# A change to a kernel

A Trainium2 kernel in Tile. Each change is traced through the code before it is run; then its result is given, and at the end why.

## The inputs

From the reference program:

~~~python
D_MODEL = 1024
BATCH = 1
SEQ = 256
DEPTH = 2
GRID_W = 64
CTX_LEN = 256
NA_HEADS = 8
NA_HEAD_DIM = 64
NA_KH = 8
NA_KW = 16
NA_W = NA_HEADS * NA_HEAD_DIM
MLA_HEADS = 8
MLA_NOPE = 64
MLA_ROPE = 32
MLA_V = 64
MLA_Q_LORA = 256
MLA_KV_LORA = 128
MLA_OUT_W = MLA_HEADS * MLA_V
ROPE_THETA = 10000.0
Q_BLOCK = 128
MIX_W = NA_W + MLA_OUT_W
IN_COLS = 3 * NA_W + MLA_Q_LORA + MLA_KV_LORA + MLA_ROPE
SPLITS = [NA_W, 2 * NA_W, 3 * NA_W, 3 * NA_W + MLA_Q_LORA, 3 * NA_W + MLA_Q_LORA + MLA_KV_LORA]
POOL_WINDOWS = (2, 4, 8, 16)
POOL_GROUPS = len(POOL_WINDOWS)
POOL_GROUP = D_MODEL // POOL_GROUPS
FFN_DIM = 2816
N_EXPERTS = 8
TOP_K = 2
EXPERT_DIM = 3584
N_ATTN_LAYERS = (DEPTH + 1) // 2
N_POOL_LAYERS = DEPTH // 2
DEEPNORM_ALPHA = (2 * DEPTH) ** 0.25
DEEPNORM_BETA = (8 * DEPTH) ** -0.25
LN_EPS = 1e-5
RMS_EPS = 1e-6
kernel_name = 'hybrid_na_mla_pool_moe_trunk'
_drawn_inputs = setup_inputs
def setup_inputs(seed: int = 0) -> dict:
    key = jax.random.key(seed)
    ks = iter(jax.random.split(key, 40))
    def nrm(shape, scale):
        return jax.random.normal(next(ks), shape, jnp.float32) * scale
    D = D_MODEL
    beta = DEEPNORM_BETA
    return {
        'x': nrm((BATCH, SEQ, D), 1.0),
        'c': nrm((BATCH, D), 1.0),
        'ctx': nrm((BATCH, CTX_LEN, D), 1.0),
        'c_ctx': nrm((D,), 1.0),
        'mod_w': nrm((DEPTH, D, 6 * D), D ** -0.5),
        'mod_b': nrm((DEPTH, 6 * D), 0.02),
        'ln1_g': 1.0 + nrm((DEPTH, D), 0.02),
        'ln1_b': nrm((DEPTH, D), 0.02),
        'ln2_g': 1.0 + nrm((DEPTH, D), 0.02),
        'ln2_b': nrm((DEPTH, D), 0.02),
        'attn_w_in': nrm((N_ATTN_LAYERS, D, IN_COLS), D ** -0.5),
        'na_rel_bias': nrm((N_ATTN_LAYERS, NA_HEADS, 2 * NA_KH - 1, 2 * NA_KW - 1), 0.5),
        'mla_q_norm': 1.0 + nrm((N_ATTN_LAYERS, MLA_Q_LORA), 0.02),
        'mla_w_q_up': nrm((N_ATTN_LAYERS, MLA_Q_LORA, MLA_HEADS * (MLA_NOPE + MLA_ROPE)), MLA_Q_LORA ** -0.5),
        'mla_kv_norm': 1.0 + nrm((N_ATTN_LAYERS, MLA_KV_LORA), 0.02),
        'mla_w_kv_up': nrm((N_ATTN_LAYERS, MLA_KV_LORA, MLA_HEADS * (MLA_NOPE + MLA_V)), MLA_KV_LORA ** -0.5),
        'attn_w_out': nrm((N_ATTN_LAYERS, MIX_W, D), MIX_W ** -0.5 * beta),
        'ffn_w_gate': nrm((N_ATTN_LAYERS, D, FFN_DIM), D ** -0.5),
        'ffn_w_up': nrm((N_ATTN_LAYERS, D, FFN_DIM), D ** -0.5),
        'ffn_w_down': nrm((N_ATTN_LAYERS, FFN_DIM, D), FFN_DIM ** -0.5 * beta),
        'pool_w': nrm((N_POOL_LAYERS, POOL_GROUPS, POOL_GROUP, POOL_GROUP), POOL_GROUP ** -0.5 * beta),
        'pool_scale': 1.0 + nrm((N_POOL_LAYERS, D), 0.02),
        'moe_router': nrm((N_POOL_LAYERS, D, N_EXPERTS), D ** -0.5),
        'moe_w_gate': nrm((N_POOL_LAYERS, N_EXPERTS, D, EXPERT_DIM), D ** -0.5),
        'moe_w_up': nrm((N_POOL_LAYERS, N_EXPERTS, D, EXPERT_DIM), D ** -0.5),
        'moe_w_down': nrm((N_POOL_LAYERS, N_EXPERTS, EXPERT_DIM, D), EXPERT_DIM ** -0.5 * beta),
    }
def setup_inputs(seed=0):
    import zlib
    import numpy as np
    out = dict(_drawn_inputs(seed))
    spreads = {}
    factors = {'na_rel_bias': 4.786, 'mla_q_norm': 8.0, 'mla_kv_norm': 8.0, 'pool_scale': 23.898}
    for name, (base, spread) in spreads.items():
        noise = np.random.default_rng([zlib.crc32(name.encode()), seed]).standard_normal(out[name].shape)
        drawn = base * np.exp(spread * noise) if base else spread * noise
        out[name] = __import__('jax').numpy.asarray(drawn.astype(out[name].dtype))
    for name, factor in factors.items():
        out[name] = (out[name] * factor).astype(out[name].dtype)
    return out
~~~

## The kernel

This version passes the check below. Parts that the changes do not touch are left out, as marked.

~~~python
from contextlib import ExitStack
import numpy as np
import concourse.bass as bass
import concourse.tile as tile
from concourse import mybir
F32 = mybir.dt.float32
F32R = mybir.dt.float32r
I32 = mybir.dt.int32
AF = mybir.ActivationFunctionType
OP = mybir.AluOpType
AX = mybir.AxisListType
PSUM = bass.MemoryType.PSUM
SP = mybir.EngineType.SP
PE = mybir.EngineType.PE
P = 128
D = 1024
KB = D // P
S = 256
# ... lines 19 to 78 left out
        self.tiles, self.m = tiles, m
# ... lines 80 to 83 left out
class Trunk:
    def __init__(self, tc, I, out, dbg=None):
        self.tc, self.nc, self.I, self.out, self.dbg = tc, tc.nc, I, out, dbg or {}
# ... lines 87 to 90 left out
        return self.psp.tile([P, 512], F32, name=name, bufs=1 if name == "o" else 3)
    def acc(self):
        return self.psa.tile([P, 512], F32, name="acc")
# ... lines 94 to 97 left out
        return pool.tile([P, 2048], F32, name="wt")
# ... lines 99 to 106 left out
    def rsqrt(self, v, n):
# ... lines 108 to 112 left out
        V.tensor_scalar(y.bitcast(I32), i, -1.0, float(0x5f3759df), op0=OP.mult, op1=OP.add)
        for _ in range(3):
            V.tensor_mul(t, y, y)
            V.scalar_tensor_tensor(t, t, -0.5, v, op0=OP.mult, op1=OP.mult)
            V.scalar_tensor_tensor(y, t, 1.5, y, op0=OP.add, op1=OP.mult)
        return y
    def split(self, hi, lo, src, eng=None):
        nc = self.nc
        nc.scalar.copy(hi, src)
        return (eng or nc.vector).tensor_sub(lo, src, hi.bitcast(F32))
    def mm3(self, out, lh, ll, rh, rl, start, stop):
        nc = self.nc
        nc.tensor.matmul(out, lh, rh, start=start, stop=False, skip_group_check=True)
        nc.tensor.matmul(out, lh, rl, start=False, stop=False, skip_group_check=True)
        return nc.tensor.matmul(out, ll, rh, start=False, stop=stop, skip_group_check=True)
    def transposes(self, dst, srcs, copy, pool=None):
        nc = self.nc
        t = (pool or self.ps)()
        for j, s in enumerate(srcs):
            nc.tensor.transpose(t[0:s.shape[1], j * P:(j + 1) * P], s, self.ident)
        copy(dst, t)
    def new_stats(self):
        return self.sm.tile([P, NT, 2], F32, name="bmv")
    def rstd(self, mv):
# ... lines 137 to 141 left out
        V.scalar_tensor_tensor(nb, mv[:, :, 0], -1.0, r, op0=OP.mult, op1=OP.mult)
# ... lines 143 to 150 left out
    def build(self):
        tc, nc, I = self.tc, self.nc, self.I
        with ExitStack() as st:
# ... lines 154 to 167 left out
            self.ident = cst[:, C_ID:C_ID + P]
# ... lines 169 to 176 left out
    def columns(self, dst, vecs):
        n = dst.shape[1]
        row = self.const.tile([n, P], F32, name=f"row{n}")
        at = 0
# ... lines 181 to 185 left out
        self.nc.tensor.transpose(t[:, 0:n], row, self.ident[0:n, 0:n])
        self.nc.vector.tensor_copy(dst, t[:, 0:n])
    def vectors(self):
        nc, I = self.nc, self.I
# ... lines 190 to 199 left out
        nc, I = self.nc, self.I
# ... lines 201 to 211 left out
    def mod_tile(self, w):
# ... lines 213 to 215 left out
        raw = self.mp.tile([P, 512], F32, name="raw")
        nc.scalar.copy(raw, t)
        return raw
    def mod_sums(self, t, w):
        for k in range(8):
            q = k % 4
            self.nc.tensor.matmul(t[q * 32:q * 32 + 32], self.cS[:, k], w[k], start=(k < 4), stop=(k >= 4),
                                  skip_group_check=True)
    def mod_cols(self, raw, dst, bias):
        nc = self.nc
        t = self.ps()
        for j in range(4):
            nc.tensor.matmul(t[:, 2 * j:2 * j + 2], raw[:, j * P:(j + 1) * P], self.cst[:, C_SELT:C_SELT + 2],
                             start=(j == 0), stop=True, skip_group_check=True)
        nc.vector.tensor_add(dst, t[:, 0:8].rearrange("p (j v) -> p j v", v=2), bias[:, :, None].to_broadcast([P, 4, 2]))
    def mod_issue(self, layer, n, finish, pool=None, on_pe=False):
        nc, I = self.nc, self.I
# ... lines 233 to 236 left out
        acc = None if on_pe else self.mp.tile([P, 512], F32, name="raw")
        job = self.mod_parts(w, mb, acc, finish)
# ... lines 239 to 242 left out
    def mod_parts(self, w, mb, acc, finish):
        nc = self.nc
        if acc is None:
            t = self.ps()
            self.mod_sums(t, w)
            acc = self.mp.tile([P, 512], F32, name="raw")
            nc.vector.tensor_add(acc, t, mb)
            yield
            finish(acc, None, self.four)
            return
        for k in range(8):
            nc.vector.scalar_tensor_tensor(acc, w[k], self.ccol[:, k:k + 1], mb if k == 0 else acc, op0=OP.mult, op1=OP.add)
            if k % 2:
                yield
        finish(acc, self.mod_bank, self.ones)
# ... lines 258 to 266 left out
    def sum_rows(self, dst):
        def finish(acc, bank, rows):
            nc = self.nc
            t = self.ps(bank)
            nc.tensor.matmul(t, rows, acc, start=True, stop=True)
            nc.scalar.copy(dst, t)
        return finish
    def sum_cols(self, dst):
        def finish(acc, bank, rows):
            nc = self.nc
            t = self.ps(bank)
            for j in range(4):
                nc.tensor.matmul(t[:, j:j + 1], acc[:, j * P:(j + 1) * P], rows[:, 0:1], start=(j == 0), stop=True,
                                 skip_group_check=True)
            nc.vector.tensor_copy(dst, t[:, 0:4])
        return finish
    def layer0_attention(self):
        tc, nc, I = self.tc, self.nc, self.I
# ... lines 285 to 287 left out
        with ExitStack() as st:
# ... lines 289 to 307 left out
            def turn_x(x, c0, k2s, copy):
                for k2 in k2s:
                    self.transposes(xT[:, 2 * k2:2 * k2 + 2, c0:c0 + S], [x[:, tt, (2 * k2 + u) * P:(2 * k2 + u + 1) * P] for u in range(2) for tt in range(2)],
                                    lambda d, t: copy(d, t.rearrange("p (u q) -> p u q", u=2)))
            turn_x(xl, 0, range(4), nc.scalar.copy)
# ... lines 313 to 321 left out
            def modulated(half):
                for k in range(half * 4, half * 4 + 4):
                    h = tmp.tile([P, 512], F32, name="sc", bufs=4)
                    nc.vector.tensor_scalar(h[:, 0:S], xT[:, k, 0:S], mcol[:, 1, k, 0:1], mcol[:, 0, k, 0:1], op0=OP.mult, op1=OP.add)
# ... lines 326 to 351 left out
            outs = [(tt, self.acc(), 0 if tt < 2 else 256) for tt in range(4)]
# ... lines 353 to 362 left out
            for tt, t, c0 in outs:
                nc.scalar.copy(lat[:, tt, c0:416], t[:, c0:416])
# ... lines 365 to 368 left out
            junk = tmp.tile([P, S], F32, name="sc", bufs=4)
# ... lines 370 to 373 left out
            nc.vector.tensor_scalar(ss[:, 0:2], ss[:, 0:2], 1.0 / 256, RMS_EPS, op0=OP.mult, op1=OP.add)
            nc.vector.tensor_scalar(ss[:, 2:6], ss[:, 2:6], 1.0 / 128, RMS_EPS, op0=OP.mult, op1=OP.add)
            rs = self.rsqrt(ss, 6)
            for tt in range(4):
                if tt < 2:
                    nc.vector.tensor_scalar(lat[:, tt, 0:256], lat[:, tt, 0:256], rs[:, tt:tt + 1], None, op0=OP.mult)
                nc.vector.tensor_scalar(lat[:, tt, 256:384], lat[:, tt, 256:384], rs[:, 2 + tt:3 + tt], None, op0=OP.mult)
# ... lines 381 to 404 left out
            qcT = ap.tile([P, 2, S], F32, name="qcT")
            kvT = ap.tile([P, 512], F32, name="kvT")
            KT = ap.tile([96, 8, 512], F32, name="t16")
            QT = ap.tile([96, 8, S], F32, name="o8")
            def latents():
                for b in range(2):
                    self.transposes(qcT[:, b], [lat[:, tt, b * P:(b + 1) * P] for tt in range(2)],
                                    lambda d, t: nc.vector.tensor_scalar(d, t[:, 0:S], self.vcol[:, 48 + b:49 + b], None, op0=OP.mult))
                self.transposes(kvT, [lat[:, tt, 256:384] for tt in range(4)],
                                lambda d, t: nc.vector.tensor_scalar(d, t, self.vcol[:, 50:51], None, op0=OP.mult))
            def latent_keys():
                krT = tmp.tile([32, 512], F32, name="sc", bufs=4)
                self.transposes(krT, [lat[:, tt, 384:416] for tt in range(4)], lambda d, t: nc.vector.tensor_copy(d, t[0:32]))
                for h in range(8):
                    nc.gpsimd.tensor_copy(KT[64:96, h], krT)
                for h2 in range(4):
                    t = self.ps()
                    for u in range(2):
                        nc.tensor.matmul(t[u * 64:u * 64 + 64], wkv[:, 2 * h2 + u, 0:64], kvT, start=True, stop=True,
                                         skip_group_check=True)
                    for u in range(2):
                        nc.scalar.copy(KT[0:64, 2 * h2 + u], t[u * 64:u * 64 + 64])
            qn2 = ap.tile([P, 2048], F32, name="va")
            def latent_queries(tt):
                qn = qn2[:, tt * 1024:tt * 1024 + 768].rearrange("p (h f) -> p h f", f=96)
                for g in range(2):
                    t = self.ps()
                    for b in range(2):
                        nc.tensor.matmul(t[:, 0:384], qcT[:, b, tt * P:(tt + 1) * P], wq[:, b, g * 384:(g + 1) * 384],
                                         start=(b == 0), stop=(b == 1))
                    nc.scalar.copy(qn[:, g * 4:g * 4 + 4], t[:, 0:384].rearrange("p (h f) -> p h f", f=96))
                rope(qn[:, :, 64:96], tt, 8)
                return qn
            def turn_queries(qn, tt):
                for g in range(2):
                    self.transposes(QT[:, g * 4:g * 4 + 4, tt * P:(tt + 1) * P], [qn[:, g * 4 + j] for j in range(4)],
                                    lambda d, t: nc.scalar.copy(d, t[0:96].rearrange("p (h q) -> p h q", h=4)))
            qaT = ap.tile([P, 4, S], F32, name="qaT")
            kaT = ap.tile([P, 4, 512], F32, name="kaT")
            for j in range(4):
                t = self.ps()
                transposed(w, j, t, S)
                nc.vector.tensor_scalar(qaT[:, j], t[:, 0:S], 0.125, None, op0=OP.mult)
                if j == 0:
                    next_mod()
                if j == 2:
                    latents()
            w = wn
            wv = self.stream_rows(w_in[:, :, 1024:1536])
            next_mod()
            qns = []
            for j in range(4):
                t = self.ps()
                transposed(w, j, t, 512)
                nc.scalar.copy(kaT[:, j], t)
                if j < 2:
                    qns.append(latent_queries(j))
                if j == 1:
                    latent_keys()
                    next_mod()
                if j > 1:
                    turn_queries(qns[j - 2], j - 2)
            rb = I["na_rel_bias"]
            brev = [self.stream_slot()[:, 0:1536] for _ in range(2)]
            for rr in range(2):
                for h in range(8):
                    nc.sync.dma_start(brev[h // 4][rr * 64:rr * 64 + 64, (h % 4) * 384:(h % 4 + 1) * 384].rearrange("p (a b) -> p a b", a=6),
                                      bass.AP(tensor=rb.tensor, offset=rb.offset + h * 465 + (5 - rr) * 31 - 48,
                                              ap=[[1, 64], [31, 6], [1, 64]]))
            next_mod()
            va = ap.tile([P, 4, 512], F32, name="va")
            bias = ap.tile([P, 3200], F32, name="lw")[:, 0:3072].rearrange("p (h a b) -> p h a b", h=8, a=6)
            mask = self.cst[:, C_MASK:C_MASK + 64]
            bflat = bias.rearrange("p h a b -> p (h a) b")
            def bias_block(j):
                t = self.ps()
                nc.tensor.matmul(t, self.cst[:, C_REV:C_REV + P], brev[j // 3][:, (j % 3) * 512:(j % 3 + 1) * 512], start=True, stop=True)
                nc.vector.tensor_add(bflat[:, j * 8:j * 8 + 8], t.rearrange("p (a b) -> p a b", a=8),
                                     mask[:, None, :].to_broadcast([P, 8, 64]))
            self.rotate_o = False
# ... lines 485 to 491 stand in the diff
                    blk, u, qt = units[i + n]
                    h = (blk % 4) * 2 + u
                    qs = slice(qt * P, (qt + 1) * P)
                    if blk < 4:
                        nc.tensor.matmul(s_ps[n], qaT[u * 64:u * 64 + 64, blk, qs], kaT[u * 64:u * 64 + 64, blk], start=True, stop=True)
                    else:
                        nc.tensor.matmul(s_ps[n], QT[:, h, qs], KT[:, h], start=True, stop=True)
                for n in range(2):
                    softmax(i + n, s_ps[n])
            def softmax(i, s_ps):
                blk, u, qt = units[i]
                h = (blk % 4) * 2 + u
                nmax = self.sm.tile([P, 1], F32, name="nmax", bufs=4)
                sc = tmp.tile([P, 512], F32, name="sc", bufs=4)
                scale = 1.0
                if blk < 4:
                    nc.vector.tensor_add(s_ps[:, 0:S], s_ps[:, 0:S],
                                         bias[:, h, 2 - 2 * qt:6 - 2 * qt].rearrange("p a b -> p (a b)"))
                nc.vector.reduce_max(nmax, s_ps, axis=AX.X, negate=True)
                if blk >= 4:
                    scale = MLA_SCALE
                    nc.vector.tensor_scalar(nmax, nmax, scale, None, op0=OP.mult)
# ... lines 514 to 527 stand in the diff
                for kt in range(4):
                    for u in range(2):
                        h = (blk % 4) * 2 + u
                        nc.tensor.matmul(o_ps[u * 64:u * 64 + 64, 0:S], v[:, kt, h * 64:h * 64 + 64], PTs[blk, u][:, kt],
                                         start=(kt == 0), stop=(kt == 3), skip_group_check=True)
                self.split(oH[:, blk], oL[:, blk], o_ps[:, 0:S])
            def out_stream(half):
                hs = slice(half * 512, (half + 1) * 512)
                for b in (4, 0):
                    w = self.stream(w_out[:, b:b + 4, hs])
                    nc.gpsimd.tensor_mul(w, w, g1[:, None, hs].to_broadcast([P, 4, 512]))
                    ws[half, b] = w
            def out_split(half, blk, hl, eng=None):
                self.split(hl[:, 0], hl[:, 1], ws[half, blk // 4 * 4][:, blk % 4], eng)
                wp[half, blk] = hl
            def project(half, n):
                blk = blocks[n]
                w = wp[half, blk]
                for tt in range(2):
                    self.mm3(y_ps[tt][half], oH[:, blk, tt * P:(tt + 1) * P], oL[:, blk, tt * P:(tt + 1) * P], w[:, 0], w[:, 1],
                             n == 0, n == KB - 1)
            outs = [(tt, self.acc(), 0) for tt in range(4)]
            def meanwhile(k2):
                if k2 in (1, 2):
                    scores(2 * k2 - 2)
                if k2 > 1:
                    next_mod()
            natural(wv, 512, outs, meanwhile)
            for tt, t, _ in outs:
                nc.scalar.copy(va[:, tt], t)
            vm = e8k(0)
            oH = e8k(1, F32R).rearrange("p a (b q) -> p (a b) q", q=S)
            oL = e8k(2, F32R).rearrange("p a (b q) -> p (a b) q", q=S)
            for tt in range(4):
                t = self.acc()
                nc.tensor.matmul(t, kvT[:, tt * P:(tt + 1) * P], wkv[:, :, 64:128], start=True, stop=True)
                nc.scalar.copy(vm[:, tt], t)
            y_ps = [[self.acc()] for tt in range(2)]
            out_stream(0)
            later, w0 = [], e8k(3, F32R)
            for i, (blk, u, qt) in enumerate(units):
                if i in (8, 16, 26):
                    self.mod_finish(int(i < 26), "o")
                    if mods:
                        self.mod_issue(*mods.pop(0))
                if i in (2, 4, 6, 8, 10, 12):
                    bias_block(i // 2 - 1)
                if i % 2 == 0 and i + 4 < len(units):
                    scores(i + 4)
                turn(i)
                if i % 4 == 0 and i:
                    values(units[i - 1][0])
                if i % 4 == 2:
                    if i > 4:
                        project(0, i // 4 - 1)
                    out_split(0, blk, w0[:, 2 * (i // 4 % 2):2 * (i // 4 % 2) + 2])
                if i == 16:
                    out_stream(1)
                if i == 19:
                    places = [ap.tile([P, 8, 512], F32R, name="t16"), ap.tile([P, 4, 512], F32R, name="o8"), e8k(0, F32R)]
                    later = [t[:, 2 * j:2 * j + 2] for t in places for j in range(t.shape[1] // 2)]
                if i > 20 and later:
                    out_split(1, blocks[8 - len(later)], later.pop(0), nc.gpsimd)
            self.ffn_first = self.ffn_load(0)
            self.ffn_parts = []
            for w in self.ffn_first[:2]:
                t = self.stream_slot().bitcast(F32R).rearrange("p (i k f) -> p i k f", i=2, k=KB)
                self.split(t[:, 0], t[:, 1], w[:, :, 0:P])
                self.ffn_parts.append((t[:, 0], t[:, 1]))
            self.pe_order = ExitStack()
            self.pe_order.enter_context(tc.manual_schedule(engines={PE}))
            values(blocks[-1])
            project(0, KB - 1)
            for tt in range(2):
                y_ps[tt].append(self.acc())
            for n in range(KB):
                project(1, n)
            t = self.ps("o")
            for i in range(4):
                nc.tensor.matmul(t, self.ones, self.cst[:, 0:512], start=True, stop=True)
# ... lines 608 to 611 left out
            for tt in range(2):
                nc.vector.tensor_scalar(xl[:, tt, 0:512], xl[:, tt, 0:512], mv[:, tt, 0:1], r[:, tt:tt + 1], op0=OP.subtract, op1=OP.mult)
# ... lines 614 to 623 left out
        I, f0 = self.I, c * 256
# ... lines 625 to 644 left out
    def ffn_back(self, a, wd, accs, first, last, tmp, eng, bufs=12):
# ... lines 646 to 653 left out
    def dense_chunk(self, hT, wg, wu, wd, bws, accs, first, last, tmp):
        nc = self.nc
        for j, bw in enumerate(bws):
            t = self.ps()
            for w, c0 in ((wg, 0), (wu, S)):
                for k in range(KB):
                    nc.tensor.matmul(t[0:bw, c0:c0 + S], w[k][:, j * P:j * P + bw], hT[k],
                                     start=(k == 0), stop=(k == KB - 1), skip_group_check=True)
# ... lines 662 to 668 left out
    def residual_stats(self, x, y, alpha=ALPHA, order=((0, 0), (0, 1), (1, 0), (1, 1))):
# ... lines 670 to 672 left out
        for tt, h in order:
# ... lines 674 to 676 left out
            else:
                nc.vector.scalar_tensor_tensor(z, z, alpha, y(tt, h), op0=OP.mult, op1=OP.add)
# ... lines 679 to 682 left out
    def layer0_ffn_and_rest(self, xn1):
        tc, nc, I = self.tc, self.nc, self.I
        with ExitStack() as st0:
# ... lines 686 to 690 left out
            with ExitStack() as st:
# ... lines 692 to 701 left out
                for k2 in range(4):
                    for j, (u, tt) in enumerate((u, tt) for u in range(2) for tt in range(2)):
                        nc.tensor.transpose(zp[k2][:, j * P:(j + 1) * P], xn1[:, tt, (2 * k2 + u) * P:(2 * k2 + u + 1) * P], self.ident)
                zs = {}
                def modulated(k2, u, on_vector):
# ... lines 707 to 710 left out
                    if on_vector:
                        nc.vector.tensor_scalar(d, t, self.ab[:, 0, k:k + 1], self.ab[:, 1, k:k + 1], op0=OP.mult, op1=OP.add)
                    else:
                        nc.scalar.activation(d, t, AF.Identity, bias=self.ab[:, 1, k:k + 1], scale=self.ab[:, 0, k:k + 1])
                def hi(k2):
                    nc.scalar.copy(h2H[:, 2 * k2:2 * k2 + 2], zs[k2].rearrange("p (u q) -> p u q", u=2))
# ... lines 717 to 737 left out
                nc.gpsimd.tensor_scalar(self.four, self.ones, self.cst[:, C_SELT:C_SELT + 1], None, op0=OP.mult)
# ... lines 739 to 744 left out
                def between(c):
# ... lines 746 to 757 left out
                    if c == 5:
                        self.vcol2 = fp.tile([P, 32], F32, name="vcol2")
                        t = self.ps()
                        nc.tensor.transpose(t[:, 0:32], self.vrow2, self.ident[0:32, 0:32])
# ... lines 762 to 793 left out
                accs = [[self.acc() for h in range(2)] for tt in range(2)]
# ... lines 795 to 797 left out
                def back(j, a, wd, m):
                    end = self.ffn_back(a, wd[:, m], accs, j in (0, LASTC), j in (LASTC - 1, NJ - 1), tmp, None)
                    if j == LASTC - 1:
                        for h in range(2):
                            hs = slice(h * 512, (h + 1) * 512)
                            for tt in range(2):
                                z = tmp.tile([P, 512], F32, name="z", bufs=2)
                                nc.vector.tensor_mul(z, accs[tt][h], self.g2[:, hs])
                                nc.vector.scalar_tensor_tensor(x[:, tt, hs], x[:, tt, hs], ALPHA, z, op0=OP.mult, op1=OP.add)
# ... lines 807 to 852 left out
                def norm(mv, r, nb):
                    for tt in range(2):
                        nc.vector.tensor_scalar(x[:, tt, hf(0)], x[:, tt, hf(0)], mv[:, tt, 0:1], r[:, tt:tt + 1], op0=OP.subtract, op1=OP.mult)
                        nc.scalar.activation(x[:, tt, hf(1)], x[:, tt, hf(1)], AF.Identity, bias=nb[:, tt:tt + 1], scale=r[:, tt:tt + 1])
                yp = [[self.acc() for h in range(2)] for tt in range(2)]
                m2.append(sums(1))
                norm(mv, r, nb)
                for h in range(2):
                    for tt in range(2):
                        nc.tensor.matmul(yp[tt][h], alpha, rows["b"][:, hf(h)], start=True, stop=False, skip_group_check=True)
                mixT = fp.tile([P, KB, S], F32, name="hT")
                A = self.A
                for c2 in range(KB // 2):
                    t = self.ps()
                    for u in range(2):
                        c = 2 * c2 + u
                        cs = slice(c * P, (c + 1) * P)
                        nc.tensor.matmul(t[:, u * S:(u + 1) * S], x[:, 0, cs], A[:, 0, c // 2], start=True, stop=False, skip_group_check=True)
                        nc.tensor.matmul(t[:, u * S + 120:(u + 1) * S], x[:, 1, cs], A[:, 1, c // 2, 120:S], start=False, stop=True,
                                         skip_group_check=True)
                    for u in range(2):
                        c = 2 * c2 + u
                        nc.vector.scalar_tensor_tensor(mixT[:, c], t[:, u * S:(u + 1) * S], self.ab1[:, 0, c:c + 1], m2[c // 4][:, c % 4],
                                                       op0=OP.mult, op1=OP.add)
# ... lines 877 to 880 left out
                def mix(h, tt):
                    for gg in range(2):
                        g = 2 * h + gg
                        for b in range(2):
                            nc.tensor.matmul(yp[tt][h][:, gg * S:(gg + 1) * S], mixT[:, 2 * g + b, tt * P:(tt + 1) * P], self.pw[:, g, b],
                                             start=False, stop=(b == 1), skip_group_check=True)
# ... lines 887 to 904 left out
        nc, I = self.nc, self.I
# ... lines 906 to 924 left out
    def to_h3(self, dst, src, k, eng=None):
        if eng:
            eng.tensor_scalar(dst, src, self.ab2[:, 0, k:k + 1], self.ab2[:, 1, k:k + 1], op0=OP.mult, op1=OP.add)
            return
        self.nc.scalar.activation(dst, src, AF.Identity, bias=self.ab2[:, 1, k:k + 1], scale=self.ab2[:, 0, k:k + 1])
    def moe(self, xn, g2b, head, order_of_pe, order_of_all):
        tc, nc, I = self.tc, self.nc, self.I
# ... lines 932 to 962 left out
        for k2 in range(4):
            for j, (u, tt) in enumerate((u, tt) for u in range(2) for tt in range(2)):
                nc.tensor.transpose(zp[k2][:, j * P:(j + 1) * P], xn[:, tt, (2 * k2 + u) * P:(2 * k2 + u + 1) * P], self.ident)
# ... lines 966 to 969 left out
        hi = lambda k2: nc.scalar.copy(hdp(k2)[0], zv(k2))
# ... lines 971 to 988 left out
        part = self.acc()
        V.memset(part[:, 0:S], 0.0)
        for k in range(KB):
            q = k % 4
            nc.tensor.matmul(part[q * 32:q * 32 + E, 0:S], self.rt[:, k], zs[k // 2][:, (k % 2) * S:(k % 2 + 1) * S], start=(k < 4), stop=(k >= 4),
                             skip_group_check=True)
# ... lines 995 to 997 left out
        t = self.acc()
        for tt in range(2):
            nc.tensor.matmul(t[:, tt * E:(tt + 1) * E], ps8[:, tt], cst[:, C_SUM8:C_SUM8 + E], start=True, stop=True,
                             skip_group_check=True)
# ... lines 1002 to 1028 left out
        t = self.acc()
        nc.tensor.matmul(t[:, 0:8], ones, sel[:, 0], start=True, stop=False, skip_group_check=True)
        nc.tensor.matmul(t[:, 0:8], ones, sel[:, 1], start=False, stop=True, skip_group_check=True)
        tp = self.acc()
        nc.tensor.matmul(tp[:, 0:8], cst[:, C_TRI:C_TRI + P], sel[:, 0], start=True, stop=True, skip_group_check=True)
        nc.tensor.matmul(tp[:, 8:16], cst[:, C_TRI:C_TRI + P], sel[:, 1], start=True, stop=False, skip_group_check=True)
        nc.tensor.matmul(tp[:, 8:16], ones, sel[:, 0], start=False, stop=True, skip_group_check=True)
# ... lines 1036 to 1040 left out
        V.scalar_tensor_tensor(key, cnt, 8.0, e8, op0=OP.mult, op1=OP.add)
# ... lines 1042 to 1054 left out
        V.scalar_tensor_tensor(p1, pos, 1.0, sel, op0=OP.add, op1=OP.mult)
# ... lines 1056 to 1080 left out
        def leftover():
# ... lines 1082 to 1086 left out
            V.tensor_scalar(cntr, cntr, 0.125, None, op0=OP.mult)
# ... lines 1088 to 1127 left out
        def gather(pr, which):
# ... lines 1129 to 1136 left out
            for k2 in range(KB // 2):
                t = self.ps()
                for u in range(2):
                    for tt in range(2):
                        nc.tensor.matmul(t[:, u * W:(u + 1) * W], xn[:, tt, (2 * k2 + u) * P:(2 * k2 + u + 1) * P], sl[:, tt, a:b],
                                         start=(tt == 0), stop=(tt == 1), skip_group_check=True)
# ... lines 1143 to 1151 left out
        def scatter_side(pi, pr):
            pr.sg = gat.tile([P, 2, NT, P], F32, name="sgT")
            pr.packs = []
            for n, members in enumerate(PACKS[pi]):
# ... lines 1156 to 1159 left out
                for tt in range(2):
                    g1h = tmp.tile([P, P], F32, name="g1h", bufs=1)
                    o = 0
                    for i in members:
                        r, off, M, _ = pr.info[i]
                        V.tensor_scalar(g1h[:, o:o + M], iota[:, off:off + M], pos_r[:, tt, r:r + 1],
                                        gate_r[:, tt, r:r + 1], op0=OP.is_equal, op1=OP.mult)
                        o += M
                    nc.tensor.transpose(t[0:rows, tt * P:(tt + 1) * P], g1h[:, 0:rows], self.ident)
# ... lines 1169 to 1196 left out
        def finish_last(i):
# ... lines 1198 to 1206 left out
            if n == 0:
                self.rotate_o = False
                pr.ts = [[self.acc(), self.acc()], [self.acc(), self.ps("o")]]
                for tt in range(2):
                    for h in range(2):
                        nc.tensor.matmul(pr.ts[tt][h], self.ident, ymoe[:, tt, h * 512:(h + 1) * 512], start=True, stop=False)
# ... lines 1213 to 1254 left out
        def spread(j):
            spreads.append(t := self.acc())
            g = gat.tile([P, NT, 224], F32, name="sl")[:, :, 0:P]
            for tt in range(2):
                V.tensor_copy(g[:, tt].rearrange("p (e f) -> p e f", e=2), gate[:, tt, 2 * j:2 * j + 2, None].to_broadcast([P, 2, HEAD]))
                nc.tensor.matmul(t[:, tt * P:(tt + 1) * P], g[:, tt], self.ident, start=True, stop=True, skip_group_check=True)
# ... lines 1261 to 1278 left out
        accs = [[self.acc() for h in range(2)] for tt in range(2)]
# ... lines 1280 to 1287 left out
        def residual():
            for tt in range(2):
                for h in range(2):
# ... lines 1291 to 1293 left out
                    V.scalar_tensor_tensor(ymoe[:, tt, hs], y, ALPHA, ymoe[:, tt, hs], op0=OP.mult, op1=OP.add)
                    V.scalar_tensor_tensor(ymoe[:, tt, hs], r_b[:, hs], ALPHA, ymoe[:, tt, hs], op0=OP.mult, op1=OP.add)
# ... lines 1296 to 1301 left out
        for n, (pi, c, r, i) in enumerate(steps):
# ... lines 1303 to 1309 left out
            if c == 0:
                pr.dacc[i] = [self.acc() for _ in range(2 if pr.info[i][2] == P else 1)]
# ... lines 1312 to 1332 left out
        for tt in range(2):
            for h in range(2):
                nc.scalar.copy(ymoe[:, tt, h * 512:(h + 1) * 512], ts[tt][h])
# ... lines 1336 to 1339 left out
        with tc.If(flag != 0):
            with tc.For_i(0, E, 1) as e:
# ... lines 1342 to 1344 left out
                accs = [[self.acc() for h in range(2)] for tt in range(2)]
                for c in range(NC):
                    self.dense_chunk(h3T, *chunk_load(e, c), block(c), accs, c == 0, c == NC - 1, tmp)
                for tt in range(2):
                    for h in range(2):
                        hs = slice(h * 512, (h + 1) * 512)
                        y = tmp.tile([P, 512], F32, name="a")
                        V.scalar_tensor_tensor(y, accs[tt][h], exg[:, tt, 0:1], g2b[:, hs], op0=OP.mult, op1=OP.mult)
# ... lines 1353 to 1361 left out
    def last_norm(self, y, sts, rows):
# ... lines 1363 to 1365 left out
        z = self.spool.tile([P, 2048], F32, name="wt").rearrange("p (t d) -> p t d", t=NT)
# ... lines 1367 to 1370 left out
        for tt in (1, 0):
            for h in (1, 0):
                hs = slice(h * 512, (h + 1) * 512)
                o = z[:, tt, hs]
                if tt + h < 2:
                    V.scalar_tensor_tensor(o, y[tt][h], mv[:, tt, 0:1], g[:, hs], op0=OP.subtract, op1=OP.mult)
                    V.scalar_tensor_tensor(o, o, r[:, tt:tt + 1], b[:, hs], op0=OP.mult, op1=OP.add)
# ... lines 1378 to 1383 left out
    def unit_front(self, xg, xp, M, wg, wu, bws, tmp):
# ... lines 1385 to 1402 left out
        for k in range(KB):
            for i, w in enumerate((wg, wu)):
                for q, (f0, f1) in enumerate(cols):
                    b = i * 64 + q * M
                    nc.tensor.matmul(t[b:b + M, 0:f1 - f0], xg[:, k], w[k][:, f0:f1],
                                     start=(k == 0), stop=(k == KB - 1), skip_group_check=True)
# ... lines 1409 to 1414 left out
    def unit_turn(self, a, M, bws, tmp):
        nc = self.nc
        t = self.ps()
        if M == P:
            aL = tmp.tile([P, 4, P], F32R, name="aT")
            aH = tmp.tile([P, 4, P], F32R, name="aH", bufs=1)
            for b, bw in enumerate(bws):
                nc.tensor.transpose(t[0:bw, b * P:(b + 1) * P], a[:, b * P:b * P + bw], self.ident)
# ... lines 1423 to 1430 left out
        for b in range(nb):
            bw = short if b == nb - 1 else P
            nc.tensor.transpose(t[0:bw, b * 64:(b + 1) * 64], a[0:64, b * P:b * P + bw], self.ident[0:64, 0:64])
        if short < P:
            nc.vector.tensor_copy(aT[:, 0:nb - 1, 0:64], t[:, 0:(nb - 1) * 64].rearrange("p (b q) -> p b q", q=64))
            f = 0
            if M == 32:
                f = M
                nc.tensor.transpose(t[:, nb * 64:nb * 64 + M], a[0:M, P:2 * P], self.ident[0:M, 0:M])
# ... lines 1440 to 1444 left out
    def unit_back(self, aT, M, wd, bws, dacc, first, last, tmp):
# ... lines 1446 to 1458 left out
        for j, bw in enumerate(bws):
            q, b = j // nb, j % nb
            for q2 in range(nd):
                nc.tensor.matmul(dacc[0][q2 * M:(q2 + 1) * M, 0:Dn], aT[0:bw, b, q * M:(q + 1) * M],
                                 wd[j][0:bw, q2 * Dn:(q2 + 1) * Dn],
                                 start=(first and j == 0), stop=(last and j == 3), skip_group_check=True)
# ... lines 1465 to 1482 left out
~~~

## The check

Each version is built for the chip and then run in the instruction-level simulator with its race detector on. The run must end, and the outputs must be finite and agree with the reference within bounds. A version can fail by a data race, a semaphore race, a deadlock, NaN or inf, wrong values, a read of memory that it has not written, or a refusal by the build. The simulator fills memory that was never written with NaN and refuses most reads of bytes that still belong to an earlier tile. Tile gives a tile its slot at its first write; tiles of one tag take their slots in the order in which the code first writes them, while other ready work may be reordered; a deadlock over slots is found when the kernel is built.

## Change 1, to the kernel above

~~~diff
--- before.py
+++ after.py
@@ -485,7 +485,8 @@
             w_out = I["attn_w_out"][0].rearrange("(k p) f -> p k f", p=P)
             blocks = (4, 5, 6, 7, 0, 1, 2, 3)
             units = [(blk, u, qt) for blk in blocks for qt in range(2) for u in range(2)]
-            scs, PTs, ws, wp = {}, {}, {}, {}
+            scs, dens, PTs, ws, wp = {}, {}, {}, {}, {}
+            dgs = ap.tile([P, 4, P], F32, name="qcT")
             def scores(i):
                 s_ps = [self.ps() for _ in range(2)]
                 for n in range(2):
@@ -514,14 +515,19 @@
                 den = self.sm.tile([P, 1], F32, name="den", bufs=4)
                 nc.scalar.activation(sc, s_ps, AF.Exp, bias=nmax, scale=scale, accum_out=den)
                 nc.vector.reciprocal(den, den)
-                nc.vector.tensor_scalar(sc, sc, den, None, op0=OP.mult)
+                dens[i] = den
                 scs[i] = sc
             def turn(i):
                 blk, u, qt = units[i]
                 if (blk, u) not in PTs:
                     PTs[blk, u] = tmp.tile([P, 4, S], F32, name="PT", bufs=5)
-                self.transposes(PTs[blk, u][:, :, qt * P:(qt + 1) * P], [scs[i][:, kt * P:(kt + 1) * P] for kt in range(4)],
-                                lambda d, t: nc.scalar.copy(d, t.rearrange("p (k q) -> p k q", k=4)), self.acc)
+                dg = dgs[:, i % 4]
+                nc.vector.tensor_scalar(dg, self.ident, dens[i], None, op0=OP.mult)
+                t = self.acc()
+                for kt in range(4):
+                    nc.tensor.matmul(t[:, kt * P:(kt + 1) * P], scs[i][:, kt * P:(kt + 1) * P], dg, start=True, stop=True,
+                                     skip_group_check=True)
+                nc.scalar.copy(PTs[blk, u][:, :, qt * P:(qt + 1) * P], t.rearrange("p (k q) -> p k q", k=4))
             def values(blk):
                 o_ps = self.ps("o")
                 v = va if blk < 4 else vm
~~~

### Trace

1. The diff, hunk by hunk.
- Hunk 1: adds the dict `dens` and an SBUF tile `dgs`, [128, 4, 128] fp32, pool `ap`, tag "qcT", shared with `qcT` ([128, 2, 256] fp32).
- Hunk 2a: removes the VectorE `tensor_scalar(sc, sc, den, ...)` from `softmax`; keeps `den` (tag "den", `bufs=4`) in `dens[i]`.
- Hunk 2b: `turn(i)` writes `dgs[:, i % 4]` on VectorE, runs four matmuls in place of four transposes into one `self.acc()` bank, then the same ScalarE copy into `PTs[blk, u]` (tag "PT", `bufs=5`).
- No semaphore is written by hand.

2. Values. A matmul gives `lhsT.T @ rhs`. Here `lhsT` is `scs[i][:, kt*128:(kt+1)*128]`, partitions q, columns k. `rhs` is `dg`, with `dg[q, q'] = ident[q, q'] * den[q]`, where `den` already holds the reciprocal after `nc.vector.reciprocal(den, den)`. So `out[k, q'] = sum_q sc[q, k] * dg[q, q'] = sc[q', k] * den[q']`. That is the normalised tile, transposed, in columns `kt*128` onward. The copy's view `"p (k q) -> p k q", k=4` matches that layout. Can `0 * inf` arise? In each row `nmax` makes the largest exponent 0, so the sum is near 1 or more and at most about 512; the reciprocal is finite and `sc` lies in about [0, 1]. The off-diagonal products are exact zeros, so each output is one product. Operands are F32, the dtype of the kernel's score matmuls on `QT` and `KT`; the error is a relative rounding on each probability.

3. Operand legality. `tensor_scalar(dg, self.ident, dens[i], None, op0=OP.mult)`: SBUF input [128, 128], fp32 pointer scalar [128, 1], SBUF output, all from partition 0, so no input starts in another quadrant. The matmul reads both operands from SBUF with K = 128, M = 128, N = 128, and writes fp32 into 128 columns of one 2 KiB bank. Each form fits its engine.

4. Four `start=True` matmuls in one bank: does a later one spoil an earlier one? The Trainium skill, "PSUM — Partial Sum Buffer", states that a first matmul clears the written-bits over the bank, not the data, and that harm comes only to a group that still accumulates. kt = 0 writes columns 0–127; kt = 1 clears the bits and writes 128–255; kt = 3 writes 384–511. Every one has `stop=True` and nothing adds later. All 512 columns on 128 partitions are written before the copy. `y_ps`, which does accumulate over `project(0, ...)`, is a different live tile and so a different bank.

5. Tag "qcT". Sizes: 2 × 256 × 4 = 2048 bytes and 4 × 128 × 4 = 2048 bytes per partition; the slot does not grow. The `bufs` of `ap` is left out; take one slot, the worst case. `qcT` is written in `latents()` (first loop, j = 2) and read only by the matmuls of `latent_queries(0)` and `(1)` (second loop, j = 0, 1). `dgs` is first written in `turn(0)`, in the units loop, later in the code. The release of `qcT` needs those eight matmuls, whose inputs `qcT` and `wq` need nothing from `dgs`. No printed line names `qcT` after `latent_queries(1)`. No cycle, no stale read.

6. First reads of `dgs`. `turn(0)` writes slice 0 whole, then reads slice 0; `turn(1..3)` do so for slices 1–3. `turn(4)` rewrites slice 0 after the matmuls of `turn(0)` read it; `turn(31)` uses slice 3. Both accesses go through one pool tile, so Tile draws the write-after-read edge TensorE to VectorE, and it points backwards in the code. No unwritten slice is read.

7. The longer life of `den`. It used to end in `softmax(i)`; it now ends in `turn(i)`. Are four slots enough? First fix the schedule of `scores`. There are 8 × 2 × 2 = 32 units. `meanwhile` calls `scores(0)` at k2 = 1 and `scores(2)` at k2 = 2: `den` 0, 1, 2, 3 take all four slots before any `turn`. The body of `natural` is left out. In the loop, i = 0 calls `scores(4)` before `turn(0)`, then `turn(1)` at i = 1, `scores(6)` and `turn(2)` at i = 2. In code order, `den` 0..5 are all live at `scores(4)`: six against `bufs=4`.

8. Is that excess a deadlock? Test it against the constant of the passing code: `sc` has `bufs=4` and already lived until `turn(i)`, so `sc` 0..5 were six against four there as well. The count is resolved by slots being given at first write with ready work reordered. The first write of `sc` 4 is `activation(sc, s_ps, AF.Exp, ..., accum_out=den)`. It waits for an "sc" slot, freed by the PE reads in `turn(0)`. Those reads need an `acc` bank and nothing from `softmax(4)`, so they are issued ahead. The printed `tc.manual_schedule(engines={PE})` begins only after the units loop.

9. The new chain at i = 0. The same activation is the first write of `den` 4, so it now waits on two releases: `den` 0 and `sc` 0.
- `den` 0 is released by the `dg` write in `turn(0)`. That needs `den` 0's reciprocal (done), `ident`, and the "qcT" slot (step 5).
- `sc` 0 is released by the four matmuls, which need that `dg` write and an `acc` bank.
So `den` 0 is freed strictly before `sc` 0, and the "den" wait is covered by the "sc" wait. What is new is a VectorE instruction on the path that frees `sc`. Its VectorE neighbours earlier in the code are `reduce_max(nmax, ...)` and the `nmax` scaling for units 4 and 5, and `reciprocal(den, den)` for 4 and 5. The reciprocals depend on the blocked activation and are not ready, so they are not placed ahead of the `dg` write. `nmax` 4 needs slot of `nmax` 0, freed by activation 0. The chain runs: `dg` 0, matmuls, activation 4; `dg` 1, matmuls, activation 5.

10. Middle trip, i = 12: `bias_block(5)`, `scores(16)`, `turn(12)`. Activation 16 waits on `den` 12 and `sc` 12. `dg` 12 uses slice 0 and needs the matmuls of `turn(8)`, earlier and independent of unit 16. Unit 16 is block 0, so `tensor_add(s_ps[:, 0:S], ..., bias...)` needs `bias` blocks already issued; `dg` 12 needs none of them. The two waiting `s_ps` tiles hold two of the 3 `ps` slots, while `turn` draws from `self.acc()`, one bank per call as before. Last trips: `scores(30)` at i = 26 waits on `turn(26)` and `turn(27)`; i = 28..31 only drain, and `dens[31]` exists. The chain ends.

11. The removed multiply ordered the PE reads of `sc` after VectorE. Those reads now follow the activation directly by a read-after-write on `sc`, and follow the reciprocal through `dg`. `scs[i]` has no printed reader besides `turn`, so unnormalised values reach nothing else. Bank use is unchanged: TensorE writes `t`, ScalarE reads it afterwards, one tile.

12. Weighing. No certain fault was found: values agree (step 2), the bank flags are harmless (step 4), the tag reuse closes (step 5). The riskiest new access is the read of `dens[i]` in `turn(i)` with six `den` tiles against four slots. It is closed by the activation line, which first writes `sc` and `den` together, and by the `dg` write, which frees `den` before the matmuls free `sc`. A slot deadlock at build ranks first among remaining risks, matmul rounding second. The version is expected to pass.

Verdict before the run: it passes the check (chance of passing: 85 in 100).

### Result

The version passed the check. It also gave the right result on a Trainium2 chip.

## Why change 1 passed

A near version deadlocked:

~~~text
DeadlockException: Deadlock detected!
Tile sc_1144 (needed by I-1148, InstActivation from kernel.py::516) is waiting for a slot of tag 'sc' (without tag= or offset=, a tile's tag is its name) of pool 'atmp' (bufs=4); all of that tag's slots are held by sc_1006, sc_1014, sc_958, sc_966.
Tile raw_1312 (needed by I-1313, InstTensorScalarPtr from kernel.py::254) is waiting for a slot of tag 'raw' (without tag= or offset=, a tile's tag is its name) of pool 'mp0' (bufs=2); all of that tag's slots are held by raw_1029, raw_1074.
[cut]
~~~

From that version to this one:

~~~diff
--- before.py
+++ after.py
@@ -486,5 +486,5 @@
             blocks = (4, 5, 6, 7, 0, 1, 2, 3)
             units = [(blk, u, qt) for blk in blocks for qt in range(2) for u in range(2)]
-            scs, PTs, ws, wp = {}, {}, {}, {}
+            scs, dens, PTs, ws, wp = {}, {}, {}, {}, {}
             dgs = ap.tile([P, 4, P], F32, name="qcT")
             def scores(i):
@@ -516,5 +516,5 @@
                 nc.scalar.activation(sc, s_ps, AF.Exp, bias=nmax, scale=scale, accum_out=den)
                 nc.vector.reciprocal(den, den)
-                nc.vector.tensor_scalar(dgs[:, i % 4], self.ident, den, None, op0=OP.mult)
+                dens[i] = den
                 scs[i] = sc
             def turn(i):
@@ -522,7 +522,9 @@
                 if (blk, u) not in PTs:
                     PTs[blk, u] = tmp.tile([P, 4, S], F32, name="PT", bufs=5)
+                dg = dgs[:, i % 4]
+                nc.vector.tensor_scalar(dg, self.ident, dens[i], None, op0=OP.mult)
                 t = self.acc()
                 for kt in range(4):
-                    nc.tensor.matmul(t[:, kt * P:(kt + 1) * P], scs[i][:, kt * P:(kt + 1) * P], dgs[:, i % 4], start=True, stop=True,
+                    nc.tensor.matmul(t[:, kt * P:(kt + 1) * P], scs[i][:, kt * P:(kt + 1) * P], dg, start=True, stop=True,
                                      skip_group_check=True)
                 nc.scalar.copy(PTs[blk, u][:, :, qt * P:(qt + 1) * P], t.rearrange("p (k q) -> p k q", k=4))
~~~

The weak place is `dgs`: four slices, indexed `i % 4`, while `scores` runs ahead. At i = 0, `scores(4)` stands in the code before `turn(0)`, and units 4 and 0 share slice 0. The rule, from the code: a slice must be written after the previous unit's reads of it, in code order. This version puts `nc.vector.tensor_scalar(dg, self.ident, dens[i], None, op0=OP.mult)` inside `turn(i)`, directly before its matmuls. Besides an `acc` bank and, at i = 0, the "qcT" slot, they depend only on `softmax(i)` and on the earlier matmuls of `turn(i - 4)`.

The near version wrote `dgs[:, i % 4]` in `softmax`. There the last write of slice 0 before the matmuls of `turn(0)` is that of unit 4. It needs `den` 4, which needs activation 4, which needs an "sc" slot, which is freed by the matmuls of `turn(0)`. The other three slots do not come free either: `turn(1)`, `turn(2)` and `turn(3)` read slices last written by units 5, 6 and 7, whose `sc` tiles are first written after `sc` 4. The message shows this wait: sc_1144, needed by the activation I-1148, with `bufs=4` all held by sc_958, sc_966, sc_1006, sc_1014. These are likely units 0 to 3, with unit 4 waiting; the message does not name units. The wait on "raw" is likely a consequence. The build found the cycle, so that version gave no program.

Six `den` tiles against four slots do not block: the `dg` write frees `den` 0 without needing unit 4.

The trace in hindsight. The forecast was right. Steps 6 and 9 decided it: each `dgs` slice is written just before its reads, and the chain `dg` 0, matmuls, activation 4 has no cycle. Steps 5 and 7 rested on left-out lines: the `bufs` of `ap`, taken as one slot, and the body of `natural`. Step 8 took the freedom to reorder from the rule stated in the check and from the passing kernel's six `sc` tiles against four slots; it saw only the printed `manual_schedule` line, not the left-out lines. Step 2 assumed the matmul rounding small. The pass settles the slot deadlock over "den", "sc" and "qcT" at build. The right result on the chip settles the rounding for these inputs.

To carry over. When a small ring indexed `i % n` is written in a stage that the code issues ahead of its reader, list writes and reads of one slice in code order and check that no later unit's write precedes the read. Then follow each waiting first write back to the instruction that frees its slot.
